# A change to a kernel

A Trainium2 kernel in raw Bass. Each change is traced through the code before it is run; then its result is given, and at the end why.

## The inputs

From the reference program:

~~~python
D_MODEL = 2048
BATCH = 1
SEQ = 256
DEPTH = 1
CHUNK = 64
N_MIXERS = 2
EPS = 1e-6
GLA_HEADS = 4
GLA_KEY_WIDTH = D_MODEL // 2
GLA_VAL_WIDTH = D_MODEL
GLA_DK = GLA_KEY_WIDTH // GLA_HEADS
GLA_DV = GLA_VAL_WIDTH // GLA_HEADS
GLA_GATE_RANK = 16
GLA_GATE_TEMP = 16.0
GLA_IN_WIDTH = 2 * GLA_KEY_WIDTH + 2 * GLA_VAL_WIDTH + GLA_GATE_RANK
S5_WIDTH = D_MODEL // 2
S5_GROUP = 16
S5_GROUPS = S5_WIDTH // S5_GROUP
S5_STATE = 64
S5_DT_MIN = 1e-3
S5_DT_MAX = 1e-1
S5_EIG_CLIP = -1e-4
MLP_HIDDEN = 4 * D_MODEL
D_MIX = D_MODEL
SB_WIDTH = D_MIX // 2
LRU_WIDTH = D_MIX - SB_WIDTH
SB_HEAD_DIM = 128
SB_HEADS = SB_WIDTH // SB_HEAD_DIM
LRU_BLOCKS = 8
LRU_BLOCK_DIM = LRU_WIDTH // LRU_BLOCKS
CONV_WIDTH = 4
LRU_C = 8.0
Q_BLOCK = 128
D_IN = 4 * SB_WIDTH + 2 * LRU_WIDTH
_drawn_inputs = setup_inputs
def setup_inputs(seed=0):
    out = dict(first_inputs(seed))
    for name, value in second_inputs(seed + 1).items():
        if name != "x":
            out[name + "_2"] = value
    return out
def setup_inputs(seed=0):
    import zlib
    import numpy as np
    out = dict(_drawn_inputs(seed))
    spreads = {}
    factors = {'gla_norm': 3.004,
     'gla_o_norm': 6.191,
     'mlp_norm': 3.675,
     'norm_gain_2': 3.952,
     'q_norm_gain_2': 8.0,
     'k_norm_gain_2': 8.0,
     'conv_b_2': 4.145,
     'lru_b_a_2': 64.0,
     'lru_b_x_2': 40.338}
    for name, (base, spread) in spreads.items():
        noise = np.random.default_rng([zlib.crc32(name.encode()), seed]).standard_normal(out[name].shape)
        drawn = base * np.exp(spread * noise) if base else spread * noise
        out[name] = __import__('jax').numpy.asarray(drawn.astype(out[name].dtype))
    for name, factor in factors.items():
        out[name] = (out[name] * factor).astype(out[name].dtype)
    return out
~~~

## The kernel

This version passes the check below. Parts that the changes do not touch are left out, as marked.

~~~python
import concourse.bass as bass
from concourse import mybir
from contextlib import ExitStack
F32 = mybir.dt.float32
F32R = mybir.dt.float32r
ALU = mybir.AluOpType
ACT = mybir.ActivationFunctionType
AX = mybir.AxisListType
P = 128
D = 2048
S = 256
TT = S // P
KT = D // P
N = 512
CK = 2
CH = KT // CK
# ... lines 17 to 19 left out
GH = 4
GDK = 256
RANK = 16
# ... lines 23 to 26 left out
MLP_BLOCKS = 4
KINDS = "kkqq" + "vr" * GH + "oooo" + ("uuuu" + "dddd") * (MLP_BLOCKS - 1) + "uuuuDDDD" \
    + "xxKKQQVVggll" + "ffff"
PANELS = len(KINDS)
FIRST_O = KINDS.index("o")
FIRST_U = KINDS.index("u")
FIRST_DL = KINDS.index("D")
FIRST_X = KINDS.index("x")
FIRST_F = KINDS.index("f")
BODY = 8
ST_X, ST_O, ST_MLP, ST_FIN, ST_N2, ST_KQ, ST_ALL = 0, 1, 5, 6, 7, 8, 12
ST_WIDTH = [TT] * ST_KQ + [TT * 4] * (ST_ALL - ST_KQ)
def count(kinds, p):
    return sum(k in kinds for k in KINDS[:p + 1])
# ... lines 41 to 50 left out
def gated_block_kernel(nc, x, gla_norm, gla_w_in, gla_w_gate_up, gla_b_gate, gla_o_norm, gla_w_out,
# ... lines 52 to 55 left out
    with ctx:
        def sb(name, shape, dt=F32):
            return ctx.enter_context(nc.sbuf_tensor(name, shape, dt))
        def sem(name):
            return ctx.enter_context(nc.semaphore(name))
# ... lines 61 to 63 left out
        xa_hi = sb("xa_hi", [P, KT, S], F32R)
        xa_lo = sb("xa_lo", [P, KT, S], F32R)
# ... lines 66 to 68 left out
        stage = sb("stage", [P, 2, TT, N])
        ident = sb("ident", [P, P])
# ... lines 71 to 76 left out
        rows = sb("rows", [P, P])
        par = sb("par", [P, P])
        qk_gain = sb("qk_gain", [P, 4])
        o_gain = sb("o_gain", [P, N])
        sums = sb("sums", [P, 80])
        ms = sb("ms", [P, ST_ALL, 8])
        rs = sb("rs", [P, ST_ALL, 8])
        scl = sb("scl", [P, 20])
# ... lines 85 to 88 left out
        gate_w = nc.alloc_sbuf_tensor_at("gate_w", [P, KT, P], F32R,
# ... lines 90 to 106 left out
        wg_raw = room(6400, KT, RANK)
# ... lines 108 to 116 left out
        junk = room(8704, D)
# ... lines 118 to 140 left out
        tp = ctx.enter_context(nc.psum_tensor("tp", [P, 2, N], F32))
        aux = ctx.enter_context(nc.psum_tensor("aux", [P, 2, N], F32))
        raw_in = [sem(f"raw_in{i}") for i in range(RING)]
        hi_ready, lo_ready = sem("hi_ready"), sem("lo_ready")
        chunk_used = sem("chunk_used")
        acc_read_act, acc_read_dve = sem("acc_read_act"), sem("acc_read_dve")
# ... lines 147 to 152 stand in the diff
        consts, pool_chain = sem("consts"), sem("pool_chain")
        ms_ready, rs_ready = sem("ms_ready"), sem("rs_ready")
        sq_ready = sem("sq_ready")
        act_chain, dve_chain = sem("act_chain"), sem("dve_chain")
        wg_hi, wg_lo = sem("wg_hi"), sem("wg_lo")
# ... lines 158 to 163 left out
        r1_ready = sem("r1_ready")
# ... lines 165 to 182 left out
        out_ready = sem("out_ready")
        out_sent = [sem(f"out_sent{i}") for i in range(2)]
        def tiles(w):
            return w.rearrange("(k p) n -> p k n", p=P)
        w_in_v, w_out_v = tiles(gla_w_in[0]), tiles(gla_w_out[0])
        up_v, down_v = tiles(mlp_w_up[0]), tiles(mlp_w_down[0])
# ... lines 189 to 195 stand in the diff
        R1S, R1H, R2, R2H, RF2, T0, T1 = 0, 2, 4, 6, 8, 10, 12
        Q_X, Q_O, Q_M, Q_F, Q_N, Q_KQ = 0, 2, 10, 18, 26, 40
# ... lines 198 to 200 left out
        def _(sp):
            def load(c, n0, it, per, src):
                n = n0 + c
                if it is None:
                    if n >= RING:
                        sp.wait_ge(lo_ready, n - RING + 1)
                elif n >= RING:
                    sp.wait_ge(lo_ready, it * per + (n - RING + 1))
                sp.dma_start(raw[:, n % RING, :, :], src).then_inc(raw_in[n % RING], 16)
# ... lines 210 to 216 stand in the diff
            with sp.Fori(0, 2) as j:
                panel(n, j, CH, w_in_v, 0, j * N)
            n += 2 * CH
            with sp.Fori(0, GH) as j:
                panel(n, j, 2 * CH, w_in_v, 0, j * N + 2 * GH * GDK)
# ... lines 222 to 226 left out
            for b in range(MLP_BLOCKS):
# ... lines 228 to 230 left out
                with sp.Fori(0, 4) as j:
                    panel(n, j, CH, down_v, b * KT, j * N)
                n += 4 * CH
            for first in (4096, 1024, 0, 2048, 3072, 5120):
                with sp.Fori(0, 2) as j:
                    panel(n, j, CH, in2_v, 0, j * N + first)
# ... lines 237 to 252 stand in the diff
                ins.then_inc(pool_chain, 1)
                pool.wait_ge(pool_chain, steps[0])
            def triangle(m, value, op, base=0):
                link(pool.memset(m, value))
                link(pool.affine_select(out=m, in_=m, compare_op=op, fill=0.0, base=base,
                                        pattern=[[-1, P]], channel_multiplier=1))
# ... lines 259 to 264 stand in the diff
            pool.dma_start(w_up_gate[0:RANK, :], gla_w_gate_up[0]).then_inc(up_in, 16)
            pool.dma_start(w_up_gate[32:32 + RANK, :], gla_w_gate_up[0]).then_inc(up_in, 16)
# ... lines 267 to 281 left out
            def power(i):
                pool.wait_ge(ms_ready, i + 1)
                w = ST_WIDTH[i]
                pool.tensor_tensor(rs[:, i, 0:w], ms[:, i, 0:w], neg_half[:, 0:w], ALU.pow)\
                    .then_inc(rs_ready, 1)
# ... lines 287 to 289 left out
            pool.wait_ge(chunk_used, CH * (FIRST_O + 1))
            pool.wait_ge(tp_lo, groups_before(FIRST_O + 1))
            pool.dma_start(fin_gain, final_norm.partition_broadcast(P)).then_inc(late_in, 16)
            pool.dma_start(lru_w[:, 0, :, :], lru_w_a_2[0].rearrange("g i j -> i g j")).then_inc(late_in, 16)
# ... lines 294 to 305 stand in the diff
                return (xa_hi, xa_lo) if kind in "kqvruxKQVgl" else (xb_hi, xb_lo)
            def multiply(t, c, it):
                n = CH * t + c
                xh, xl = operand(KINDS[t])
                if c == 0:
                    if t >= 2:
                        for s, kinds in ((acc_read_act, "kqvruxKQVgl"), (acc_read_dve, "kqvouDdxKQVf")):
                            pe.wait_ge(s, at(lambda q: count(kinds, q - 2), t, it))
                first = KINDS[t] != KINDS[t - 1] and KINDS[t] in "oudDxf" or t == 0
                if first:
                    if t == 0:
                        pe.wait_ge(tp_lo, c + 1)
                    else:
                        src = {"o": lambda q: FIRST_O - 8 + 1 + 2 * (c // 2),
# ... lines 320 to 322 left out
                        pe.wait_ge(tp_lo, at(lambda q: groups_before(src(q) + 1) + c % 2 + 1, t, it))
                pe.wait_ge(lo_ready, at(lambda q: CH * q + c + 1, t, it))
# ... lines 325 to 334 left out
            def group(g0, g, it_wait, src):
                if it_wait is not None:
                    pe.wait_ge(tp_hi, it_wait)
                    pe.wait_ge(tp_lo, it_wait)
                for k in range(2):
                    for tt in range(TT):
                        last = pe.transpose(tp[:, g % 2, (2 * k + tt) * P:(2 * k + tt + 1) * P],
                                            src(k, tt), ident[:, :])
                last.then_inc(tp_ready, 1)
            def turn_panel(t, it):
                q = t - 1
                kind = KINDS[q]
                if kind in "qx":
                    pe.wait_ge(stage_act, at(lambda u: count("quxKQ", u - 1), t, it))
                if kind == "o":
                    pe.wait_ge(h_added, count("odD", q))
                else:
                    pe.wait_ge(stage_dve, at(lambda u: count("qruDxKQgl", u - 1), t, it))
                for g in range(2):
                    def src(k, tt):
                        f = 2 * g + k
                        if kind in "oD":
                            j = (q - KINDS.index(kind)) * 4 + f
# ... lines 358 to 365 stand in the diff
                                         start=kt == 0 and i == 0, stop=kt == KT - 1 and i == 1)
                last.then_inc(low_ready, 1)
            def gate_up(i):
                tt, half = divmod(i, 2)
                pe.wait_ge(low_out, 1)
                if i >= 2:
                    pe.wait_ge(gate_out, i - 1)
                else:
                    pe.wait_ge(up_in, 48)
                pe.matmul(aux[:, (i + 1) % 2, :], g_low[:, tt * P:(tt + 1) * P],
                          w_up_gate[:, half * N:(half + 1) * N], start=True, stop=True)\
                    .then_inc(gate_ready, 1)
# ... lines 378 to 461 left out
            def sb_values(hd):
# ... lines 463 to 465 left out
                b = aux[:, hd % 2, :]
                w = wts[:, hd % 2, :]
                v = slice(hd * P, (hd + 1) * P)
                pe.matmul(b[:, 0:S], v2[:, 0, v], w[:, 0:S], start=True, stop=False, skip_group_check=True)
                pe.matmul(b[:, P:S], v2[:, 1, v], w[:, S:S + P], start=False, stop=True,
# ... lines 471 to 493 stand in the diff
                        suffix_sums(0)
                        suffix_sums(1)
# ... lines 496 to 500 left out
                        turn_keys(c - 4)
                if t in (3, 4) and c in (5, 7):
# ... lines 503 to 510 stand in the diff
                    (sb_logits, sb_breaks, sb_values)[c // 2](2 * (t - 55) + c % 2)
            def run(t, it=None):
# ... lines 513 to 526 stand in the diff
                for t in range(FIRST_U + 1, FIRST_U + 1 + BODY):
                    run(t, it)
            for t in range(FIRST_U + 1 + BODY * (MLP_BLOCKS - 1), PANELS):
                run(t)
        def panel_done(eng, t, it):
            eng.wait_ge(chunk_used, at(lambda q: CH * q, t, it))
        @block.scalar
        def _(act):
            steps = [0]
            def link(ins):
                steps[0] += 1
                ins.then_inc(act_chain, 1)
                act.wait_ge(act_chain, steps[0])
            def split_hi(t, c, it):
# ... lines 541 to 543 left out
                act.wait_ge(raw_in[n % RING], at(lambda q: 16 * ((CH * q + RING + c) // RING + 1), t, it))
                act.wait_ge(chunk_used, at(lambda q: CH * q + c + 1, t, it))
                act.activation(w_hi[:, n % RING, :, :], raw[:, n % RING, :, :], ACT.Copy)\
                    .then_inc(hi_ready, 1)
            def split_x(g, bank, dst, k0, gain, wait):
                act.wait_ge(tp_ready, wait)
                if gain is None:
                    act.activation(dst[:, k0:k0 + 2, :].rearrange("p a b -> p (a b)"), tp[:, bank, :],
                                   ACT.Copy).then_inc(tp_hi, 1)
                    return
                for k in range(2):
                    ins = act.activation(dst[:, k0 + k, :], tp[:, bank, k * S:(k + 1) * S], ACT.Copy,
                                         scale=par[:, gain + k0 + k:gain + k0 + k + 1])
                ins.then_inc(tp_hi, 1)
# ... lines 558 to 569 left out
            def squares(src, tt, col, junk_to):
                act.activation(junk_to, src, ACT.Square, accum_out=sums[:, col:col + 1])\
                    .then_inc(sq_ready, 1)
                sq_count[0] += 1
                act.wait_ge(sq_ready, sq_count[0])
            sq_count = [0]
            def before(t, c, it):
# ... lines 577 to 579 left out
                if c == 0 and t:
# ... lines 581 to 617 left out
                    if prev == "u":
# ... lines 619 to 621 left out
                        act.wait_ge(rs_ready, ST_MLP + 1)
                        act.activation(stage[:, b, 0, :], acc[:, b, 0, :], ACT.Relu,
                                       scale=rs[:, ST_MLP, 0:1]).then_inc(acc_read_act, 1)
                        act.wait_ge(acc_read_act, at(lambda u: count("kqvruxKQVgl", u - 1), t, it))
                        act.sem_inc(stage_act, 1)
                    if prev in "xKQ":
# ... lines 628 to 630 left out
                        act.activation(stage[:, b, 0, :], acc[:, b, 0, :], ACT.Copy,
                                       scale=scl[:, R2:R2 + 1]).then_inc(acc_read_act, 1)
                        act.wait_ge(acc_read_act, count("kqvruxKQVgl", q))
                        act.sem_inc(stage_act, 1)
                    if prev == "V":
                        j = q - 54
                        panel_done(act, t, it)
                        act.activation(v2[:, 0, j * N:(j + 1) * N], acc[:, b, 0, :], ACT.Copy,
                                       scale=scl[:, R2:R2 + 1]).then_inc(acc_read_act, 1)
                        act.wait_ge(acc_read_act, count("kqvruxKQVgl", q))
                        act.sem_inc(v2_act, 1)
                if prev == "o" and c == 1:
                    j = q - FIRST_O
# ... lines 644 to 650 stand in the diff
                        squares(h[:, tt, j * N:(j + 1) * N], tt, Q_F + 4 * tt + j, junk_h)
                    act.sem_inc(h_squared, 1)
                if prev == "D" and c == 3:
                    j = q - FIRST_DL
# ... lines 655 to 661 stand in the diff
                            move_first(qry_t[:, 4 * (q - 2):4 * (q - 2) + 2, :], G)
                        if prev == "r":
                            split_x(None, g, xb_hi, 4 * ((t - 6) // 2) + 2 * g, None, G)
                        if prev == "o":
                            split_x(None, g, xa_hi, 4 * (q - FIRST_O) + 2 * g, C_MLP, G)
# ... lines 667 to 674 left out
                if prev and prev in "gl" and c == (7 if q == 57 else 3):
                    for g in range(2):
                        k = 4 * (q - 56) + 2 * g
# ... lines 678 to 709 stand in the diff
                            act.wait_ge(suf_ready, i + 1)
                            act.activation(log_a[:, tt, half * N:(half + 1) * N], aux[:, (i + 1) % 2, :],
# ... lines 712 to 716 left out
                if (t, c) in ((3, 6), (4, 1), (4, 6), (5, 1)):
                    hd = ((3, 6), (4, 1), (4, 6), (5, 1)).index((t, c))
                    act.wait_ge(sc_ready, hd + 1)
                    act.activation(scores[0:64, hd, 0:S], aux[0:64, hd % 2, 0:S], ACT.Copy)
                    act.activation(scores[0:64, hd, S:S + P], aux[0:64, hd % 2, S + P:2 * S], ACT.Copy)\
                        .then_inc(sc_act, 1)
                if prev == "v" and c == 3:
                    hd = (t - 5) // 2
# ... lines 725 to 734 stand in the diff
                        if blk == 0:
                            act.wait_ge(lam_ready, 1)
                        act.activation(th_r[:, blk % 4, :], aux[:, blk % 2, 0:S], ACT.Tanh,
                                       bias=lru_par[:, L_BA + blk:L_BA + blk + 1], scale=0.5)
                        act.activation(th_i[:, blk % 4, :], aux[:, blk % 2, S:2 * S], ACT.Tanh,
                                       bias=lru_par[:, L_BX + blk:L_BX + blk + 1], scale=0.5)\
# ... lines 741 to 747 stand in the diff
                            sp4 = lru_par[:, L_SP + col:L_SP + col + 1]
                            neg4 = lru_par[:, L_NEG + col:L_NEG + col + 1]
# ... lines 750 to 756 stand in the diff
                    act.wait_ge(kq_sq, q - 50 + 1)
                    act.activation(sq2, stage[:, b, :, :], ACT.Square).then_inc(kq_red, 1)
# ... lines 759 to 778 left out
            for j in range(4):
# ... lines 780 to 797 stand in the diff
                for t in range(FIRST_U + 1, FIRST_U + 1 + BODY):
# ... lines 799 to 802 left out
        def _(dve):
            steps = [0]
            def link(ins):
                steps[0] += 1
                ins.then_inc(dve_chain, 1)
                dve.wait_ge(dve_chain, steps[0])
            def split_lo(t, c, it):
# ... lines 810 to 812 left out
                dve.wait_ge(hi_ready, at(lambda q: CH * q + RING + c + 1, t, it))
                dve.tensor_tensor(w_lo[:, n % RING, :, :], raw[:, n % RING, :, :],
                                  w_hi[:, n % RING, :, :].bitcast(F32), ALU.subtract).then_inc(lo_ready, 1)
            def rest_x(bank, hi, lo, k0, gain, wait):
                dve.wait_ge(tp_hi, wait)
                if gain is None:
                    dve.tensor_tensor(lo[:, k0:k0 + 2, :].rearrange("p a b -> p (a b)"), tp[:, bank, :],
                                      hi[:, k0:k0 + 2, :].rearrange("p a b -> p (a b)").bitcast(F32),
                                      ALU.subtract).then_inc(tp_lo, 1)
                    return
                for k in range(2):
                    ins = dve.scalar_tensor_tensor(
                        out=lo[:, k0 + k, :], in0=tp[:, bank, k * S:(k + 1) * S],
                        scalar=par[:, gain + k0 + k:gain + k0 + k + 1],
                        in1=hi[:, k0 + k, :].bitcast(F32), op0=ALU.mult, op1=ALU.subtract)
                ins.then_inc(tp_lo, 1)
            def move_second(dst, done, scale=None):
# ... lines 830 to 832 left out
                src = tp[:, 1, :].rearrange("p (a b) -> p a b", b=S)
# ... lines 834 to 837 left out
            def mean(i, src, width):
                dve.tensor_scalar(ms[:, i, 0:ST_WIDTH[i]], src, 1.0 / width, EPS, ALU.mult, ALU.add)\
                    .then_inc(ms_ready, 1)
            def half_panel(t, it, dst, scale):
                panel_done(dve, t, it)
                dve.tensor_scalar(dst, acc[:, (t - 1) % 2, 1, :], scale, None, ALU.mult)\
                    .then_inc(acc_read_dve, 1)
                dve.wait_ge(acc_read_dve, count("kqvouDdxKQVf", t - 1))
            def scale_queries(hd):
                if hd >= 2:
                    dve.wait_ge(sc_ready, hd - 1)
                if hd % 2 == 0:
                    dve.wait_ge(tp_hi, groups_before(4 + hd // 2))
                    dve.wait_ge(tp_lo, groups_before(4 + hd // 2))
                for c in range(4):
# ... lines 853 to 856 left out
                    ins = dve.tensor_tensor(
# ... lines 858 to 860 left out
                ins.then_inc(sq_q, 1)
            def before(t, c, it):
                prev = KINDS[t - 1] if t else ""
                q = t - 1
# ... lines 865 to 870 stand in the diff
                        dve.sem_inc(stage_dve, 1)
                    if prev == "v":
# ... lines 873 to 875 left out
                        dve.sem_inc(vals_dve, 1)
                    if prev == "r":
# ... lines 878 to 885 left out
                        dve.wait_ge(rs_ready, ST_O + hd + 1)
                        for tt in range(TT):
                            ins = dve.scalar_tensor_tensor(
# ... lines 889 to 891 left out
                        ins.then_inc(o_read, 1)
# ... lines 893 to 906 left out
                    if prev == "u":
# ... lines 908 to 912 left out
                        dve.wait_ge(stage_act, at(lambda u: count("quxKQ", u - 1), t, it))
                        dve.tensor_tensor(stage[:, b, :, :], stage[:, b, :, :], stage[:, b, :, :],
                                          ALU.mult).then_inc(stage_dve, 1)
                    if prev in "xKQ":
# ... lines 917 to 919 left out
                        if prev == "x":
                            dve.sem_inc(stage_dve, 1)
                        else:
                            dve.wait_ge(stage_act, count("quxKQ", q))
                            dve.sem_inc(kq_sq, 1)
                    if prev == "V":
                        j = q - 54
                        half_panel(t, it, v2[:, 1, j * N:(j + 1) * N], scl[:, R2 + 1:R2 + 2])
                        dve.sem_inc(v2_dve, 1)
                    if prev and prev in "gl":
                        dve.wait_ge(silu_act, count("rgl", q))
                        dve.scalar_tensor_tensor(out=stage[:, b, :, :], in0=stage[:, b, :, :], scalar=1.0,
                                                 in1=zt2, op0=ALU.add, op1=ALU.mult).then_inc(stage_dve, 1)
                    if prev == "f":
# ... lines 934 to 949 stand in the diff
                    dve.wait_ge(h_squared, j + 1)
# ... lines 951 to 957 stand in the diff
                            move_second(qry_t[:, 4 * (q - 2) + 2:4 * (q - 2) + 4, :], G)
                        if prev == "r":
                            rest_x(g, xb_hi, xb_lo, 4 * ((t - 6) // 2) + 2 * g, None, G)
# ... lines 961 to 970 left out
                if prev and prev in "gl" and c == (7 if q == 57 else 3):
# ... lines 972 to 977 left out
                    for g in range(2):
                        dve.wait_ge(tp_ready, groups_before(t) + g + 1)
                        if q > 56:
                            dve.wait_ge(tp_lo, groups_before(t))
                        dve.tensor_tensor(prod[:, g, :], tp[:, g, :],
                                          mixed[:, k0 + 2 * g:k0 + 2 * g + 2, :].rearrange("p a b -> p (a b)"),
                                          ALU.mult).then_inc(prod_out, 1)
                    for g in range(2):
                        k = 4 * (q - 56) + 2 * g
                        dve.wait_ge(tp_hi, groups_before(t) + g + 1)
# ... lines 988 to 994 stand in the diff
                    else:
                        move_second(q2_t[:, k:k + 2, :], groups_before(t) + 2, qk_gain[:, 2:3])
                if t == FIRST_U and c == 2:
                    dve.wait_ge(sq_ready, 18)
# ... lines 999 to 1002 left out
                if t == FIRST_X and c == 4:
                    dve.wait_ge(sq_ready, 34)
# ... lines 1005 to 1011 left out
                if t == FIRST_X and c == 6:
                    dve.wait_ge(rs_ready, ST_FIN + 1)
# ... lines 1014 to 1017 left out
                    mean(ST_N2, scl[:, T1:T1 + 2], D)
                if t == FIRST_X and c == 7:
                    dve.wait_ge(rs_ready, ST_N2 + 1)
                    link(dve.tensor_tensor(scl[:, R2:R2 + 2], rs[:, ST_FIN, 0:2], rs[:, ST_N2, 0:2],
# ... lines 1022 to 1041 stand in the diff
                            out=log_a[:, tt, :],
                            in0=z_gate[:, 2 * tt:2 * tt + 2, :].rearrange("p a b -> p (a b)"),
                            scalar=0.0, in1=log_a[:, tt, :], op0=ALU.min, op1=ALU.subtract)\
                            .then_inc(log_ready, 1)
                if t == 2:
                    if c == 1:
# ... lines 1048 to 1059 left out
                        dve.scalar_tensor_tensor(out=qk_gain[:, 2:3], in0=qk_gain[:, 0:1],
                                                 scalar=HD ** -0.5, in1=qk_gain[:, 1:2],
                                                 op0=ALU.mult, op1=ALU.mult).then_inc(lam_ready, 1)
# ... lines 1063 to 1076 left out
                if (t, c) in ((3, 6), (4, 1), (4, 6), (5, 1)):
                    hd = ((3, 6), (4, 1), (4, 6), (5, 1)).index((t, c))
                    dve.wait_ge(sc_ready, hd + 1)
                    dve.tensor_copy(scores[64:128, hd, 64:S], aux[64:128, hd % 2, 64:S])
                    dve.tensor_copy(scores[64:128, hd, S + 64:S + P], aux[64:128, hd % 2, 2 * S - 64:2 * S])\
                        .then_inc(sc_dve, 1)
                if prev == "v" and c == 4:
# ... lines 1084 to 1097 stand in the diff
                            if w == 3:
                                ins = dve.tensor_scalar(
                                    conv[:, i, :], lru_x[:, i, w:w + S], wcol,
                                    par[:, C_CB + 4 * j + i:C_CB + 4 * j + i + 1], ALU.mult, ALU.add)
                            else:
                                ins = dve.scalar_tensor_tensor(
                                    out=conv[:, i, :], in0=lru_x[:, i, w:w + S], scalar=wcol,
                                    in1=conv[:, i, :], op0=ALU.mult, op1=ALU.add)
                        if w:
                            link(ins)
                        else:
# ... lines 1109 to 1124 stand in the diff
                            ins = dve.tensor_tensor_scan(lru_h[:, 4 * j + i, :], lru_a[:, i, :],
                                                         th_i[:, i, :], 0.0, ALU.mult, ALU.add)
                        ins.then_inc(lru_done, 1)
                if prev and prev in "KQ":
# ... lines 1129 to 1135 left out
                    if c == 3:
                        dve.wait_ge(rs_ready, ST_KQ + i + 1)
                        st = stage[:, b, :, :].rearrange("p t (n d) -> p (t n) d", d=HD)
                        dve.tensor_tensor(st, st, rs[:, ST_KQ + i, :].unsqueeze(2).to_broadcast([P, 8, HD]),
                                          ALU.mult).then_inc(stage_dve, 1)
                if 55 <= t <= 58:
                    if c in (1, 2):
                        hd = 2 * (t - 55) + c - 1
                        dve.wait_ge(ln_out, hd + 1)
                        dve.scalar_tensor_tensor(out=soft_sp[:, hd % 2, :], in0=aux[:, hd % 2, 0:384],
                                                 scalar=0.0, in1=soft[:, hd % 2, :], op0=ALU.max,
                                                 op1=ALU.add).then_inc(sp_out, 1)
                    if c in (5, 6):
                        hd = 2 * (t - 55) + c - 5
                        dve.wait_ge(y_ready, hd + 1)
                        dve.tensor_copy(y_t[:, hd, :], aux[:, hd % 2, 0:S]).then_inc(y_out, 1)
            def run(t, it=None):
                for c in range(CH):
                    before(t, c, it)
# ... lines 1155 to 1177 stand in the diff
                for t in range(FIRST_U + 1, FIRST_U + 1 + BODY):
                    run(t, it)
# ... lines 1180 to 1199 left out
~~~

## The check

Each version is built for the chip and then run in the instruction-level simulator with its race detector on. The run must end, and the outputs must be finite and agree with the reference within bounds. A version can fail by a data race, a semaphore race, a deadlock, NaN or inf, wrong values, a read of memory that it has not written, or a refusal by the build. The simulator fills memory that was never written with NaN and refuses most reads of bytes that still belong to an earlier tile.

## Change 1, to the kernel above

~~~diff
--- before.py
+++ after.py
@@ -147,6 +147,7 @@
         stage_act, stage_dve = sem("stage_act"), sem("stage_dve")
         tp_ready = sem("tp_ready")
         tp_hi, tp_lo = sem("tp_hi"), sem("tp_lo")
+        norm_in = sem("norm_in")
         par_in, par_turned, par_ready = sem("par_in"), sem("par_turned"), sem("par_ready")
         x_in = [sem(f"x_in{i}") for i in range(4)]
         gain_in, up_in, wg_in = sem("gain_in"), sem("up_in"), sem("wg_in")
@@ -189,7 +190,7 @@
         in2_v, out2_v = tiles(w_in_2[0]), tiles(w_out_2[0])
         x_v = x[0].rearrange("(t p) d -> p t d", p=P)
         out_v = out[0].rearrange("(t p) d -> p t d", p=P)
-        par_src = [(gla_norm[0], 16), (mlp_norm[0], 16), (final_norm, 16), (norm_gain_2[0], 16),
+        par_src = [(mlp_norm[0], 16), (final_norm, 16), (norm_gain_2[0], 16),
                    (conv_w_2[0], 32), (lru_lambda_2[0], 8), (lru_b_a_2[0], 8), (lru_b_x_2[0], 8),
                    (conv_b_2[0], 8)]
         C_GLA, C_MLP, C_N2, C_CONV, C_LAM, C_BA, C_BX, C_CB = 0, 16, 48, 64, 96, 104, 112, 120
@@ -210,7 +211,7 @@
             def panel(n0, it, per, view, row, col):
                 for c in range(CH):
                     load(c, n0, it, per, view[:, bass.ds(row + CK * c, CK), bass.ds(col, N)])
-            n = 0
+            sp.dma_start(rows[0:KT, :], gla_norm[0].rearrange("(b p) -> b p", p=P)).then_inc(norm_in, 16)
             panel(0, None, CH, w_in_v, 0, GH * GDK)
             panel(CH, None, CH, w_in_v, 0, GH * GDK + N)
             n = 2 * CH
@@ -237,16 +238,15 @@
                 n += 2 * CH
             with sp.Fori(0, 4) as j:
                 panel(n, j, CH, out2_v, 0, j * N)
+            for j in range(4):
+                for tt in range(TT):
+                    sp.wait_ge(out_ready, TT * j + tt + 1)
+                    sp.dma_start(out_v[:, tt, j * N:(j + 1) * N], stage[:, j % 2, tt, :])\
+                        .then_inc(out_sent[j % 2], 16)
+            for s in out_sent:
+                sp.wait_ge(s, 16 * TT * 2)
         @block.gpsimd
         def _(pool):
-            row = 0
-            for src, k in par_src:
-                if k == 32:
-                    src = src.rearrange("w (b p) -> (w b) p", p=P)
-                else:
-                    src = src.rearrange("(b p) -> b p", p=P)
-                pool.dma_start(rows[row:row + k, :], src).then_inc(par_in, 16)
-                row += k
             steps = [0]
             def link(ins):
                 steps[0] += 1
@@ -259,6 +259,14 @@
             link(pool.memset(ident[:, :], 0.0))
             link(pool.affine_select(out=ident[:, :], in_=ident[:, :], compare_op=ALU.not_equal,
                                     fill=1.0, base=0, pattern=[[-1, P]], channel_multiplier=1))
+            row = KT
+            for src, k in par_src:
+                if k == 32:
+                    src = src.rearrange("w (b p) -> (w b) p", p=P)
+                else:
+                    src = src.rearrange("(b p) -> b p", p=P)
+                pool.dma_start(rows[row:row + k, :], src).then_inc(par_in, 16)
+                row += k
             pool.memset(neg_half[:, :], -0.5).then_inc(consts, 1)
             link(pool.memset(gate_w[:, :, :].bitcast(F32), 0.0))
             link(pool.memset(w_up_gate, 0.0))
@@ -294,12 +302,6 @@
             pool.dma_start(lru_w[:, 1, :, :], lru_w_x_2[0].rearrange("g i j -> i g j")).then_inc(late_in, 16)
             for i in range(ST_MLP, ST_ALL):
                 power(i)
-            for j in range(4):
-                pool.wait_ge(out_ready, j + 1)
-                pool.dma_start(out_v[:, :, j * N:(j + 1) * N], stage[:, j % 2, :, :])\
-                    .then_inc(out_sent[j % 2], 16)
-            for s in out_sent:
-                pool.wait_ge(s, 32)
         @block.tensor
         def _(pe):
             def operand(kind):
@@ -358,8 +360,14 @@
                             return h[:, tt, j * P:(j + 1) * P]
                         return stage[:, q % 2, tt, f * P:(f + 1) * P]
                     group(None, g, at(lambda u: groups_before(u) + g - 1, t, it), src)
+            def turn_x(g):
+                if g % 2 == 0:
+                    pe.wait_ge(x_in[g // 2], 16)
+                group(0, g, g - 1 if g >= 2 else None,
+                      lambda k, tt: h[:, tt, (2 * g + k) * P:(2 * g + k + 1) * P])
             def gate_low():
                 pe.wait_ge(wg_lo, 1)
+                pe.wait_ge(tp_lo, CH)
                 for kt in range(KT):
                     for i, xs in enumerate((xa_hi, xa_lo)):
                         last = pe.matmul(aux[:, 0, 0:S], gate_w[:, kt, :], xs[:, kt, :],
@@ -471,23 +479,30 @@
                           skip_group_check=True).then_inc(y_ready, 1)
             def after(t, c, it):
                 prev = KINDS[t - 1] if t else ""
-                if t >= 1 and prev in "qroguDxl" and c == 2:
-                    turn_panel(t, it)
-                if t >= 1 and prev in "KQ" and c == 4:
+                late = 6 if prev in "KQ" else 3 if prev == "r" and t < FIRST_O else 2
+                if t >= 1 and prev in "qroguDxlKQ" and c == late:
                     turn_panel(t, it)
                 if t == 0:
-                    if c == 1:
-                        pass
+                    if c == 0:
+                        turn_x(2)
+                        turn_x(3)
+                    if 1 <= c <= 4:
+                        turn_x(c + 3)
+                    if c == 4:
+                        pe.wait_ge(par_in, 16 * len(par_src))
+                        pe.wait_ge(par_ready, 1)
+                        pe.transpose(aux[:, 1, 0:P], rows[:, :], ident[:, :]).then_inc(par_turned, 1)
+                    if c == 6:
+                        gate_low()
                     if c == 7:
-                        gate_low()
+                        pe.wait_ge(par_ready, 2)
+                        gate_up(0)
+                        gate_up(1)
                 if t == 1:
                     if c == 1:
-                        gate_up(0)
-                        gate_up(1)
-                    if c == 3:
                         gate_up(2)
                         gate_up(3)
-                    if c == 7:
+                    if c == 6:
                         span_sums()
                 if t == 2:
                     if c == 0:
@@ -503,8 +518,8 @@
                     gla_scores((t - 3) * 2 + (c - 5) // 2)
                 if prev == "v" and c == 2:
                     gla_out((t - 5) // 2)
-                if prev == "x" and c >= 6:
-                    b = 4 * (t - 1 - FIRST_X) + 2 * (c - 6)
+                if t >= 2 and KINDS[t - 2] == "x" and c < 2:
+                    b = 4 * (t - 2 - FIRST_X) + 2 * c
                     lru_gates(b)
                     lru_gates(b + 1)
                 if 55 <= t <= 58 and c < 6:
@@ -513,14 +528,11 @@
                 for c in range(CH):
                     multiply(t, c, it)
                     after(t, c, it)
-            pe.wait_ge(par_in, 16 * len(par_src))
             pe.wait_ge(pool_chain, 2)
-            pe.transpose(aux[:, 1, 0:P], rows[:, :], ident[:, :]).then_inc(par_turned, 1)
-            for g in range(CH):
-                if g % 2 == 0:
-                    pe.wait_ge(x_in[g // 2], 16)
-                group(0, g, g - 1 if g >= 2 else None,
-                      lambda k, tt: h[:, tt, (2 * g + k) * P:(2 * g + k + 1) * P])
+            pe.wait_ge(norm_in, 16)
+            pe.transpose(aux[:, 1, 0:KT], rows[0:KT, :], ident[0:KT, 0:KT]).then_inc(par_turned, 1)
+            turn_x(0)
+            turn_x(1)
             for t in range(FIRST_U + 1):
                 run(t)
             with pe.Fori(0, MLP_BLOCKS - 1) as it:
@@ -644,7 +656,7 @@
                     act.wait_ge(h_added, count("odD", q))
                     for tt in range(TT):
                         squares(h[:, tt, j * N:(j + 1) * N], tt, Q_M + 4 * tt + j, junk_h)
-                if prev == "D" and c == 1:
+                if prev == "D" and c == 0:
                     j = q - FIRST_DL
                     act.wait_ge(h_added, count("odD", q))
                     for tt in range(TT):
@@ -655,7 +667,7 @@
                     act.wait_ge(stage_dve, count("qruDxKQgl", q))
                     for tt in range(TT):
                         squares(h[:, tt, j * N:(j + 1) * N], tt, Q_N + 4 * tt + j, junk_h)
-                if c == 3 and prev and prev in "qrouDx":
+                if prev and prev in "qrouDx" and c == (4 if prev == "r" and t < FIRST_O else 3):
                     for g in range(2):
                         G = at(lambda u: groups_before(u) + g + 1, t, it)
                         if prev == "q" and g == 0:
@@ -678,32 +690,44 @@
                         act.wait_ge(prod_out, 2 * (q - 56) + g + 1)
                         act.activation(xb_hi[:, k:k + 2, :].rearrange("p a b -> p (a b)"),
                                        prod[:, g, :], ACT.Copy).then_inc(tp_hi, 1)
-                if c == 5 and prev and prev in "KQ":
+                if c == 7 and prev and prev in "KQ":
                     k = 4 * ((q - 50) % 2)
                     if prev == "K":
                         move_first(k2_t[:, k:k + 2, :], groups_before(t) + 1)
                     else:
                         move_first(q2_t[:, k:k + 2, :], groups_before(t) + 1, qk_gain[:, 2:3])
+                if t == 0:
+                    if 2 <= c <= 5:
+                        g = c + 2
+                        split_x(None, g % 2, xa_hi, 2 * g, C_GLA, g + 1)
+                    if c == 3:
+                        act.wait_ge(wg_in, 16)
+                        act.wait_ge(pool_chain, 3)
+                        act.activation(gate_w[:, :, 0:RANK], wg_raw, ACT.Copy).then_inc(wg_hi, 1)
+                    if c in (5, 6):
+                        squares(h[:, c - 5, :], c - 5, Q_X + c - 5, junk)
                 if t == 1:
-                    if c == 5:
-                        act.preload_act_table_set("natural_log_exp_and_others")
-                        for tt in range(TT):
+                    if c in (2, 4):
+                        if c == 2:
+                            act.preload_act_table_set("natural_log_exp_and_others")
+                        for tt in ((c - 2) // 2,):
                             act.wait_ge(gate_out, 2 * tt + 2)
                             z = z_gate[:, 2 * tt:2 * tt + 2, :].rearrange("p a b -> p (a b)")
                             link(act.activation(log_a[:, tt, :], z, ACT.Abs))
                             link(act.activation(log_a[:, tt, :], log_a[:, tt, :], ACT.Exp, scale=-1.0))
                             act.activation(log_a[:, tt, :], log_a[:, tt, :], ACT.Ln, bias=1.0)\
                                 .then_inc(ln_ready, 1)
-                    if c == 7:
+                    if c == 5:
+                        act.wait_ge(par_ready, 2)
                         t0 = lru_par[:, L_T:L_T + 8]
                         link(act.activation(t0, par[:, C_LAM:C_LAM + 8], ACT.Abs))
                         link(act.activation(t0, t0, ACT.Exp, scale=-1.0))
                         act.activation(t0, t0, ACT.Ln, bias=1.0).then_inc(lam_act, 1)
-                if t == 2:
-                    if c == 1:
+                    if c == 7:
                         act.wait_ge(span_ready, 1)
                         act.activation(decay.rearrange("p a b -> p (a b)"), aux[:, 0, 0:80], ACT.Exp)\
                             .then_inc(decay_ready, 1)
+                if t == 2:
                     if c in (1, 3):
                         for i in (c - 1, c):
                             tt, half = divmod(i, 2)
@@ -725,10 +749,10 @@
                     act.wait_ge(o_ready, hd + 1)
                     for tt in range(TT):
                         squares(aux[:, tt, :], tt, Q_O + 2 * hd + tt, junk_o)
-                if (prev == "x" and c == 7) or (t >= 2 and KINDS[t - 2] == "x" and c == 1):
-                    j = (q if c == 7 else q - 1) - FIRST_X
+                if t >= 2 and KINDS[t - 2] == "x" and c in (1, 2):
+                    j = q - 1 - FIRST_X
                     for i in range(2):
-                        blk = 4 * j + 2 * (c == 1) + i
+                        blk = 4 * j + 2 * (c - 1) + i
                         act.wait_ge(lru_mm, blk + 1)
                         if blk == 4:
                             act.wait_ge(lru_done, 1)
@@ -741,7 +765,7 @@
                             .then_inc(lru_th, 1)
                 if t >= 2 and KINDS[t - 2] == "x":
                     j = q - 1 - FIRST_X
-                    if c == 2:
+                    if c == 3:
                         act.wait_ge(lru_th, 4 * j + 4)
                         for i in range(4):
                             col = 4 * j + i
@@ -750,7 +774,7 @@
                             act.activation(lru_a[:, i, :], th_r[:, i, :], ACT.Exp, bias=neg4, scale=neg4)
                             last = act.activation(lru_u[:, i, :], th_r[:, i, :], ACT.Tanh, bias=sp4, scale=sp4)
                         last.then_inc(lru_exp, 1)
-                    if c == 4:
+                    if c == 5:
                         act.wait_ge(lru_sq, j + 1)
                         act.activation(lru_u, lru_u, ACT.Sqrt, scale=0.25).then_inc(lru_root, 1)
                 if prev and prev in "KQ" and c == 1:
@@ -780,18 +804,11 @@
                 act.dma_start(h[:, :, j * N:(j + 1) * N], x_v[:, :, j * N:(j + 1) * N])\
                     .then_inc(x_in[j], 16)
             act.dma_start(wg_raw, w_in_v[:, :, 2 * GH * GDK + 2 * D:]).then_inc(wg_in, 16)
+            act.wait_ge(par_ready, 1)
             for n in range(RING):
+                split_x(None, n % 2, xa_hi, 2 * n, C_GLA, n + 1)
                 act.wait_ge(raw_in[n], 16)
                 act.activation(w_hi[:, n, :, :], raw[:, n, :, :], ACT.Copy).then_inc(hi_ready, 1)
-                if n == 0:
-                    act.wait_ge(par_ready, 1)
-                for g in (2 * n, 2 * n + 1):
-                    split_x(None, g % 2, xa_hi, 2 * g, C_GLA, g + 1)
-            for tt in range(TT):
-                squares(h[:, tt, :], tt, Q_X + tt, junk)
-            act.wait_ge(wg_in, 16)
-            act.wait_ge(pool_chain, 3)
-            act.activation(gate_w[:, :, 0:RANK], wg_raw, ACT.Copy).then_inc(wg_hi, 1)
             for t in range(FIRST_U + 1):
                 run(t)
             with act.Fori(0, MLP_BLOCKS - 1) as it:
@@ -865,6 +882,8 @@
                 b = q % 2
                 if c == 0 and t:
                     if prev == "k":
+                        if q == 0:
+                            dve.wait_ge(rs_ready, 1)
                         half_panel(t, it, keys[:, 1, q * N:(q + 1) * N], rs[:, ST_X, 1:2])
                     if prev == "q":
                         half_panel(t, it, stage[:, b, 1, :], scl[:, R1S + 1:R1S + 2])
@@ -934,16 +953,15 @@
                         j = q - FIRST_F
                         panel_done(dve, t, it)
                         if j >= 2:
-                            dve.wait_ge(out_sent[j % 2], 16)
+                            dve.wait_ge(out_sent[j % 2], 16 * TT)
                         for tt in range(TT):
-                            ins = dve.scalar_tensor_tensor(
+                            dve.scalar_tensor_tensor(
                                 out=stage[:, b, tt, :], in0=h[:, tt, j * N:(j + 1) * N],
                                 scalar=rs[:, ST_FIN, tt:tt + 1], in1=acc[:, b, tt, :],
-                                op0=ALU.mult, op1=ALU.add)
-                        ins.then_inc(acc_read_dve, 1)
-                        dve.wait_ge(acc_read_dve, count("kqvouDdxKQVf", q))
-                        dve.sem_inc(out_ready, 1)
-                if prev == "D" and c == 2:
+                                op0=ALU.mult, op1=ALU.add).then_inc(out_ready, 1)
+                        dve.wait_ge(out_ready, TT * (j + 1))
+                        dve.sem_inc(acc_read_dve, 1)
+                if prev == "D" and c == 1:
                     j = q - FIRST_DL
                     if j == 0:
                         dve.wait_ge(late_in, 48)
@@ -951,7 +969,7 @@
                     dve.tensor_tensor(h[:, :, j * N:(j + 1) * N], h[:, :, j * N:(j + 1) * N],
                                       fin_gain[:, j * N:(j + 1) * N].unsqueeze(1).to_broadcast([P, TT, N]),
                                       ALU.mult).then_inc(stage_dve, 1)
-                if c == 3 and prev and prev in "qrouDx":
+                if prev and prev in "qrouDx" and c == (4 if prev == "r" and t < FIRST_O else 3):
                     for g in range(2):
                         G = at(lambda u: groups_before(u) + g + 1, t, it)
                         if prev == "q" and g == 1:
@@ -988,7 +1006,7 @@
                         dve.tensor_tensor(xb_lo[:, k:k + 2, :].rearrange("p a b -> p (a b)"), prod[:, g, :],
                                           xb_hi[:, k:k + 2, :].rearrange("p a b -> p (a b)").bitcast(F32),
                                           ALU.subtract).then_inc(tp_lo, 1)
-                if c == 5 and prev and prev in "KQ":
+                if c == 7 and prev and prev in "KQ":
                     k = 4 * ((q - 50) % 2) + 2
                     if prev == "K":
                         move_second(k2_t[:, k:k + 2, :], groups_before(t) + 2)
@@ -1022,20 +1040,38 @@
                                            ALU.mult))
                     dve.tensor_scalar(scl[:, R2H:R2H + 2], scl[:, R2:R2 + 2], 0.5, None, ALU.mult)\
                         .then_inc(r2_ready, 1)
-                if t == 1:
-                    if c == 0:
+                if t == 0:
+                    if 2 <= c <= 5:
+                        g = c + 2
+                        rest_x(g % 2, xa_hi, xa_lo, 2 * g, C_GLA, g + 1)
+                    if c == 4:
+                        dve.wait_ge(wg_hi, 1)
+                        dve.tensor_tensor(gate_w[:, :, 32:32 + RANK], wg_raw,
+                                          gate_w[:, :, 0:RANK].bitcast(F32), ALU.subtract).then_inc(wg_lo, 1)
+                    if c == 5:
+                        dve.wait_ge(par_turned, 2)
+                        dve.tensor_copy(par[:, KT:P], aux[:, 1, KT:P]).then_inc(par_ready, 1)
+                    if c == 7:
                         dve.wait_ge(low_ready, 1)
                         dve.tensor_copy(g_low, aux[:, 0, 0:S]).then_inc(low_out, 1)
-                    if c in (2, 4):
-                        for i in (c - 2, c - 1):
+                        dve.wait_ge(sq_ready, 2)
+                        mean(ST_X, sums[:, Q_X:Q_X + 2], D)
+                if t == 1 and c == 0:
+                    dve.wait_ge(rs_ready, 1)
+                    dve.tensor_scalar(scl[:, R1S:R1S + 2], rs[:, ST_X, 0:2], GDK ** -0.5, None, ALU.mult)
+                    link(dve.tensor_scalar(scl[:, R1H:R1H + 2], rs[:, ST_X, 0:2], 0.5, None, ALU.mult))
+                    dve.sem_inc(r1_ready, 1)
+                if t == 1:
+                    if c in (1, 2):
+                        for i in (2 * c - 2, 2 * c - 1):
                             tt, half = divmod(i, 2)
                             dve.wait_ge(gate_ready, i + 1)
                             dve.scalar_tensor_tensor(
                                 out=z_gate[:, i, :], in0=aux[:, (i + 1) % 2, :],
                                 scalar=rs[:, ST_X, tt:tt + 1], in1=b_gate[:, half * N:(half + 1) * N],
                                 op0=ALU.mult, op1=ALU.add).then_inc(gate_out, 1)
-                    if c in (6, 7):
-                        tt = c - 6
+                    if c in (4, 6):
+                        tt = (c - 4) // 2
                         dve.wait_ge(ln_ready, tt + 1)
                         dve.wait_ge(gate_out, 4)
                         dve.scalar_tensor_tensor(
@@ -1084,14 +1120,14 @@
                     hd = (t - 5) // 2
                     dve.wait_ge(sq_ready, 2 + 2 * hd + 2)
                     mean(ST_O + hd, sums[:, Q_O + 2 * hd:Q_O + 2 * hd + 2], N)
-                if prev == "x" and c in (4, 5):
+                if prev == "x" and c in (5, 6):
                     j = q - FIRST_X
-                    if c == 4:
+                    if c == 5:
                         dve.wait_ge(tp_hi, groups_before(t + 1))
                         dve.wait_ge(tp_lo, groups_before(t + 1))
-                    if c == 4 and j == 1:
+                    if c == 5 and j == 1:
                         dve.wait_ge(lru_mm, 4)
-                    for w in ((3, 2) if c == 4 else (1, 0)):
+                    for w in ((3, 2) if c == 5 else (1, 0)):
                         for i in range(4):
                             col = C_CONV + 8 * w + 4 * j + i
                             wcol = par[:, col:col + 1]
@@ -1109,16 +1145,16 @@
                             ins.then_inc(conv_ready, 1)
                 if t >= 2 and KINDS[t - 2] == "x":
                     j = q - 1 - FIRST_X
-                    if c == 2:
+                    if c == 3:
                         dve.wait_ge(lru_th, 4 * j + 4)
                         link(dve.scalar_tensor_tensor(out=th_i, in0=th_i, scalar=1.0, in1=conv,
                                                       op0=ALU.add, op1=ALU.mult))
-                    if c == 3:
+                    if c == 4:
                         dve.wait_ge(lru_exp, j + 1)
                         link(dve.tensor_tensor(th_r, lru_a, lru_a, ALU.mult))
                         dve.scalar_tensor_tensor(out=lru_u, in0=th_r, scalar=1.0, in1=lru_u,
                                                  op0=ALU.add, op1=ALU.mult).then_inc(lru_sq, 1)
-                    if c == 5:
+                    if c == 7:
                         dve.wait_ge(lru_root, j + 1)
                         link(dve.tensor_tensor(th_i, lru_u, th_i, ALU.mult))
                         for i in range(4):
@@ -1155,23 +1191,13 @@
                     if t < PANELS:
                         split_lo(t, c, it)
             dve.wait_ge(par_turned, 1)
-            dve.tensor_copy(par[:, :], aux[:, 1, 0:P]).then_inc(par_ready, 1)
+            dve.tensor_copy(par[:, 0:KT], aux[:, 1, 0:KT]).then_inc(par_ready, 1)
             dve.wait_ge(par_ready, 1)
             for n in range(RING):
+                rest_x(n % 2, xa_hi, xa_lo, 2 * n, C_GLA, n + 1)
                 dve.wait_ge(hi_ready, n + 1)
                 dve.tensor_tensor(w_lo[:, n, :, :], raw[:, n, :, :], w_hi[:, n, :, :].bitcast(F32),
                                   ALU.subtract).then_inc(lo_ready, 1)
-                for g in (2 * n, 2 * n + 1):
-                    rest_x(g % 2, xa_hi, xa_lo, 2 * g, C_GLA, g + 1)
-            dve.wait_ge(wg_hi, 1)
-            dve.tensor_tensor(gate_w[:, :, 32:32 + RANK], wg_raw, gate_w[:, :, 0:RANK].bitcast(F32),
-                              ALU.subtract).then_inc(wg_lo, 1)
-            dve.wait_ge(sq_ready, 2)
-            mean(ST_X, sums[:, Q_X:Q_X + 2], D)
-            dve.wait_ge(rs_ready, 1)
-            dve.tensor_scalar(scl[:, R1S:R1S + 2], rs[:, ST_X, 0:2], GDK ** -0.5, None, ALU.mult)
-            link(dve.tensor_scalar(scl[:, R1H:R1H + 2], rs[:, ST_X, 0:2], 0.5, None, ALU.mult))
-            dve.sem_inc(r1_ready, 1)
             for t in range(FIRST_U + 1):
                 run(t)
             with dve.Fori(0, MLP_BLOCKS - 1) as it:
~~~

### Trace

1. Hunks in order.
- New semaphore `norm_in`. `gla_norm` leaves `par_src`, so 8 sources remain.
- SP loads `rows[0:KT]` first. SP also takes the output stores, one per `tt`.
- Pool issues the parameter loads after `ident`, from row 16, and loses the stores.
- PE: `turn_x`, a `tp_lo` wait in `gate_low`, later turns for r and K/Q, the gate work spread over t=0 and t=1, and LRU gates in the next panel.
- ACT: D squares at c=0, r splits at c=4, K/Q moves at c=7, prologue work moved into t=0, log work at t=1 c=2 and 4, LRU steps one later.
- DVE: the matching moves, `par` copied in two parts, `rs_ready` waited at t=1, output counts per `tt`.

2. Rows. The rest is 16+16+16+32+8+8+8+8 = 112, and with KT=16 that makes 128. `row = KT` starts right behind SP's rows. PE waits `norm_in` 16 and `pool_chain` 2 (memset and select of `ident`), then transposes a [16,128] operand with `ident[0:KT, 0:KT]` into `aux[:, 1, 0:KT]`. The Pool loads touch other partitions. The full transpose at t=0 c=4 waits `par_in` 128 and `par_ready` 1, so DVE has finished reading aux bank 1. The C_ offsets are unchanged and columns 16..127 are copied at DVE c=5 behind `par_turned` 2.

3. RING is left out. The old prologue covers eight groups through `(2 * n, 2 * n + 1)`, which gives RING=4.

4. The x groups. PE writes tp banks 0 and 1, and ACT and DVE split groups 0 and 1. PE c=0 multiplies after `tp_lo` 1 and `lo_ready` 1, then turns group 2 (waits 1 of each tp count) and group 3 (waits 2). Group g goes out after c=g-3 with wait g-1, which frees the bank of g-2. ACT takes group 4 at c=2, when PE has turned it after c=1. Group 7 is turned after c=4 with wait 6, supplied by ACT and DVE c=3. ACT reads it at c=5. `multiply(0,7)` needs `tp_lo` 8, from DVE c=5. `lo_ready` 5 comes from `split_lo(0,0)`. No cycle.

5. Gate weights. ACT c=3 waits `wg_in` and `pool_chain` 3 (the memset of `gate_w`). DVE c=4 waits `wg_hi`. PE c=6 waits `wg_lo` and `tp_lo` 8, and writes aux bank 0. DVE c=7 copies `g_low`; PE after c=7 waits `par_ready` 2, `low_out` 1 and `up_in` 48, then writes banks 1 and 0. Both banks have been read. PE gets past c=6 without anything DVE does at c=7, so there is no loop.

6. Does `g_low` or `z_gate` collide with `junk` if they share room space? The placement is left out. ACT finishes its squares at c=6 and then runs `split_hi(0,6)`, giving `hi_ready` 11. DVE passes `split_lo(0,6)`, which needs 11, before its c=7 work. They are ordered whatever the addresses. `wg_raw` spans 6400..6655 and `junk` starts at 8704. The squares read all of `h`; `tp_ready` 8, waited just before them, carries x_in[3] through PE.

7. Row statistics. `mean(ST_X, ...)` waits `sq_ready` 2 from ACT c=5 and 6. DVE at t=1 c=0 waits `rs_ready` 1 before `half_panel` reads `rs`, then makes R1S and R1H and raises `r1_ready`. Does ACT's half of the k panel wait too? Formerly DVE's prologue waited `rs_ready` before `split_lo(0,0)`, so `chunk_used` 8 carried that order. Now the mean sits at DVE c=7 and chunk 7 needs DVE only through c=5 (`tp_lo` 8), so that path is gone. ACT's k lines are left out; the semaphore `r1_ready` exists for another engine to wait on, but where it is waited is not printed. This stays open as a risk. If ACT does wait it at t=1 c=0, DVE raises it without needing ACT beyond `split_hi(0,7)`.

8. t=1. DVE c=1 consumes gates 0 and 1; PE after c=1 issues 2 and 3 with `gate_out` 1 and 2; DVE c=2 consumes them. ACT c=2 waits `gate_out` 2, c=4 waits 4. DVE c=4 and 6 wait `ln_ready` 1 and 2. PE c=6 runs `span_sums` after DVE c=6; ACT c=7 reads bank 0. ACT reads `par` at c=5 after `par_ready` 2. DVE reading its own `par` later is ordered by `gate_ready`, raised after PE waited `par_ready` 2. The suffix sums at t=2 c=0 already preceded the `decay` read in text, so their own waits (left out) are needed in either version.

9. Turns. For r at t=6, 8, 10, PE c=3 is matched by ACT and DVE c=4. At t=12 all use 2 and 3, and panel o's c=6 comes later. K/Q turn at c=6 after DVE's c=3 `stage_dve`; moves are at c=7. At t=55 c=0 PE has only `lo_ready` 441, meaning `split_lo(54,4)`. That precedes the old c=5 move as well, so the order must come from a wait in the lines left out. The count it would need is unchanged.

10. D panels. ACT c=0 waits `h_added`, squares and raises `h_squared`. DVE raises the add at c=0 and scales at c=1. PE turns at c=2. FIRST_X c=4 still needs 34 squares: 2+8+8+8+8. Any new overlap of `junk_h` cannot be seen.

11. LRU, t=50. Conv j=0 was made at t=49 c=5 and 6. PE c=0 gives blocks 0 and 1, c=1 gives 2 and 3. ACT reads them at c=1 and 2. DVE c=3 reads `conv` under `link`, then c=5 overwrites it for j=1 behind `lru_mm` 4. ACT c=3 makes `lru_exp`, DVE c=4 `lru_sq`, ACT c=5 `lru_root`, DVE c=7 `lru_done`. At t=51 block 4 waits `lru_done` 1 before overwriting `th_r` and `th_i`. Each wait points backward.

12. Outputs. Each j raises `out_ready` by 2; SP waits 2j+tt+1 and DVE instructions raise it in order. Each j adds 32 to one `out_sent`; DVE j=2 waits 32, which only both stores of j=0 can give. The end waits 64. Is SP stuck in loads at that time? The last load, n=511, needs `lo_ready` 508, given by `split_lo(62,7)` (chunk 507). DVE's wait for the store is at t=63 c=0, one step later, so SP has been released. PE's reuse of `acc` follows `dve.wait_ge(out_ready, TT * (j + 1))`.

13. Weighing. No printed line yields a fault. The riskiest access is ACT's k-panel read of `rs`, whose old transitive order has gone; only an unseen wait, probably on `r1_ready`, closes it. Were it missing, a data race would come first. Among printed accesses, the riskiest is the `g_low` write beside `junk`, closed by `dve.wait_ge(hi_ready, ...)` in `split_lo(0,6)`. The forecast is that the version passes.

Verdict before the run: it passes the check (chance of passing: 80 in 100).

### Result

The version passed the check.

## Why change 1 passed

A near version failed with a data race:

~~~text
RaceCondition: Single-core race (core 0)
READ(xa_hi) without proper synchronization with prior op WRITE(xa_hi) which is Activation instruction #30, but this READ is only synchronized with Activation instructions through #28.
Prior Instruction I-7764 : ACT Activation wait:S[tp_ready]>=8 out=[dt.float32r@xa_hi_set+3584:[[4096, 128], [1, 256]]] in=[dt.float32@tp_set+512:[[1024, 128], [1, 256]], 0, dt.float32@par_set+14:[[128, 128], [1, 1]], 0] func=ActivationFunctionType.Copy 
[cut]
~~~

From that version to this one:

~~~diff
--- before.py
+++ after.py
@@ -368,4 +368,5 @@
             def gate_low():
                 pe.wait_ge(wg_lo, 1)
+                pe.wait_ge(tp_lo, CH)
                 for kt in range(KT):
                     for i, xs in enumerate((xa_hi, xa_lo)):
@@ -492,5 +493,5 @@
                         pe.wait_ge(par_ready, 1)
                         pe.transpose(aux[:, 1, 0:P], rows[:, :], ident[:, :]).then_inc(par_turned, 1)
-                    if c == 5:
+                    if c == 6:
                         gate_low()
                     if c == 7:
@@ -1051,8 +1052,7 @@
                         dve.wait_ge(par_turned, 2)
                         dve.tensor_copy(par[:, KT:P], aux[:, 1, KT:P]).then_inc(par_ready, 1)
-                    if c == 6:
+                    if c == 7:
                         dve.wait_ge(low_ready, 1)
                         dve.tensor_copy(g_low, aux[:, 0, 0:S]).then_inc(low_out, 1)
-                    if c == 7:
                         dve.wait_ge(sq_ready, 2)
                         mean(ST_X, sums[:, Q_X:Q_X + 2], D)
~~~

The easiest place to break is `gate_low()`. It multiplies all 16 `kt` tiles of `xa_hi` and `xa_lo`, while the change now makes groups 4 to 7 inside t=0. Group 7 (tiles 14 and 15) is written last, at ACT and DVE c=5.

In the near version PE called `gate_low()` after c=5. By then `multiply(0,5)` had given `tp_lo` 6. `wg_lo` comes from DVE c=4, behind `rest_x` of group 6. Nothing ordered PE after group 7.

The message fits: the prior write waits `S[tp_ready]>=8` and starts at `xa_hi_set+3584`, which is 14 × 256. Its scalar is `par_set+14`.

`pe.wait_ge(tp_lo, CH)` requires 8 completions. DVE raises the eighth only after `rest_x` waited `tp_hi` 8, so it covers both `xa_hi` and `xa_lo`. Moving the call to c=6 alone would leave only `tp_lo` 7 (not run). The wait closes no cycle: group 7 is turned after PE c=4, before it.

In the kernel before the change, `gate_low()` ran at c=7, after `multiply(0,7)` had waited `tp_lo` 8. The rule, that in this kernel such a read on PE needs a wait reaching the completion of its last writer, comes from the message and the code.

On a chip. No chip run of this version is shown, and a pass in the simulator leaves that open.

The trace in hindsight. The forecast was right. Steps 4 and 5 decided it: group 7 is finished at c=5, and PE "waits `wg_lo` and `tp_lo` 8". Step 5 checked that wait for a cycle but did not say that `wg_lo` reaches only group 6, so the place most easily broken was not ranked; step 13 chose the `rs` read and `g_low` beside `junk`. Steps 7, 9 and 10 rested on left-out lines: ACT's wait before reading `rs`, the wait ordering the moved keys and queries before t=55, and the use of `junk_h`. The race-free run indicates that these accesses are ordered, without showing by which lines.

To carry over. When a consumer of a whole buffer is moved earlier among steps that fill that buffer piece by piece, count which piece each of its waits reaches, and require one that reaches the last piece.
